# A change to a kernel

A Trainium2 kernel in raw Bass. Each change is traced through the code before it is run; then its result is given, and at the end why.

## The inputs

From the reference program:

~~~python
D_MODEL = 1024
BATCH = 1
SEQ = 512
DEPTH = 1
MEM_LEN = 256
CONV_W = 512
CONV_WIDTH = 3
ATT_HEADS = 8
ATT_DH = 64
ATT_W = ATT_HEADS * ATT_DH
MOBA_BLOCK = 256
MOBA_TOPK = 3
Q_CHUNK = 16
MEM_HEADS = 4
MEM_DH = 128
MEM_W = MEM_HEADS * MEM_DH
NUM_BUCKETS = 32
MAX_EXACT = NUM_BUCKETS // 2
MAX_DISTANCE = 1024
D_FF = 2816
FFN_CONV_WIDTH = 3
N_BRANCHES = 3
RMS_EPS = 1e-6
NEG = -1e30
IN_SPLITS = [CONV_W, CONV_W, CONV_W, ATT_W, ATT_W, ATT_W, MEM_W, D_MODEL, D_MODEL, D_MODEL]
IN_COLS = sum(IN_SPLITS)
IN_OFFSETS = list(np.cumsum(IN_SPLITS)[:-1])
SSD_EXPAND = 2
SSD_D_INNER = SSD_EXPAND * D_MODEL
SSD_HEAD_DIM = 64
SSD_N_HEADS = SSD_D_INNER // SSD_HEAD_DIM
SSD_N_GROUPS = 4
SSD_D_STATE = 128
SSD_CONV = 4
SSD_CHUNK = 128
SSD_CONV_DIM = SSD_D_INNER + 2 * SSD_N_GROUPS * SSD_D_STATE
ATT_HEAD_DIM = 64
ATT_N_HEADS = D_MODEL // ATT_HEAD_DIM
ATT_N_KV = 4
ATT_WINDOW = 128
ATT_BLOCK = 128
ATT_SCALE = ATT_HEAD_DIM ** -0.5
ROPE_THETA = 500000.0
MOE_TOP_K = 2
def setup_inputs(seed=0):
    out = dict(first_inputs(seed))
    for name, value in second_inputs(seed + 1).items():
        if name != "x":
            out[name + "_2"] = value
    return out
def setup_inputs(seed=0):
    import zlib
    import numpy as np
    out = dict(_drawn_inputs(seed))
    spreads = {}
    factors = {'g_mem': 5.799,
     'b_gate': 8.0,
     'ffn_conv_b': 5.062,
     'norm1_g_2': 5.168,
     'conv_b_2': 4.745,
     'ssd_norm_g_2': 6.269,
     'q_norm_g_2': 8.0,
     'k_norm_g_2': 8.0,
     'sinks_2': 64.0,
     'norm2_g_2': 4.455,
     'b_router_group_2': 8.0,
     'b_router_expert_2': 8.0,
     'd_skip_2': 32.673}
    for name, (base, spread) in spreads.items():
        noise = np.random.default_rng([zlib.crc32(name.encode()), seed]).standard_normal(out[name].shape)
        drawn = base * np.exp(spread * noise) if base else spread * noise
        out[name] = __import__('jax').numpy.asarray(drawn.astype(out[name].dtype))
    for name, factor in factors.items():
        out[name] = (out[name] * factor).astype(out[name].dtype)
    return out
~~~

## The kernel

This version passes the check below. Parts that the changes do not touch are left out, as marked.

~~~python
import math
from contextlib import ExitStack
import numpy as np
import concourse.bass as bass
from concourse import mybir
F32 = mybir.dt.float32
F32R = mybir.dt.float32r
BF16 = mybir.dt.bfloat16
I32 = mybir.dt.int32
ACT = mybir.ActivationFunctionType
ALU = mybir.AluOpType
AX = mybir.AxisListType.X
# ... lines 13 to 31 left out
    at, out = 0, {}
# ... lines 33 to 163 left out
    def at(self, name, key=0):
        return (self.sem(name), self.value[name, key]) if self.made else (name, 0)
# ... lines 166 to 171 left out
    def wait_ge(self, sem, value):
        if self.seen.get(id(sem), 0) < value:
            self.seen[id(sem)] = value
            self.i.wait_ge(sem, value)
# ... lines 176 to 181 left out
    def take(self, key, back, at=None):
# ... lines 183 to 200 left out
def two_layers(nc, dram, out):
    ctx = ExitStack()
    with ctx:
# ... lines 204 to 206 left out
        at, tick = ev.at, ev.tick
# ... lines 208 to 229 left out
        def area(off, n):
            return AR[:, off:off + n]
# ... lines 232 to 335 left out
        GUs = [WRo + 8192, WRo, WRo + 12288, WRo + 20480, WRo + 24576, HTo]
# ... lines 337 to 357 left out
        YC = [AR[:, o + 2048 * k:o + 2048 * k + 2048].rearrange("p (j d) -> p j d", j=2)
              for o in GUs[4:6] for k in range(2)]
        IOT, PG = GB[:, 0:512], GB[:, 512:1024]
        YA2 = dram["ya"].rearrange("(t j) d -> t j d", j=2)
        NBLK = 64 * CAP // 128
        END = NBLK - 1
# ... lines 364 to 387 left out
        def tensor(e):
# ... lines 389 to 951 left out
                    e.wait_ge(*at("a_out", ("hr", i, k // 4)))
                    m = e.i.matmul(PS[:, b, 0:72], HR[:, k, 128 * i:128 * i + 128], WR72[:, k, :],
                                   start=k == 0, stop=k == 7)
                m.then_inc(*tick("acc", ("rl", i)))
            for u in range(2):
                for i in range(4):
                    m = last(i, 0, u)
                if u == 0:
                    m.then_inc(*tick("w_read", ("oo0", 0)))
            last(0, 1, 0)
            last(1, 1, 0)
            last(0, 1, 1)
            last(1, 1, 1)
            turned_row(0)
            last(2, 1, 0)
            last(2, 1, 1)
            turned_row(1)
            logits(0)
            last(3, 1, 0).then_inc(*tick("w_read", ("oo1", 0)))
            logits(1)
            turned_row(2)
            last(3, 1, 1, 0, 4)
            logits(2)
            last(3, 1, 1, 4, 8)
            turned_row(3)
            logits(3)
            b, was = banks.take("rank", ("v_out", "pos"), bs[2, 1])
            e.wait_ge(*at(*was))
            for i in range(4):
                for u in range(i + 1):
                    e.wait_ge(*at("v_out", ("v16", i)))
                    m = e.i.matmul(PS[:, b, 64 * i:64 * i + 64], BT16[:, 0:128] if u == i else BT16[:, 128:256],
                                   V16[:, u, :], start=u == 0, stop=u == i)
            m.then_inc(*tick("acc", "rank"))
            b, was = banks.take("count", ("v_out", "cnt"), bs[0, 1])
            e.wait_ge(*at(*was))
            for u in range(4):
                m = e.i.matmul(PS[:, b, 0:64], BT16[:, 128:256], V16[:, u, :], start=u == 0, stop=u == 3)
            m.then_inc(*tick("acc", "count"))
            b, was = banks.take("tab", ("v_out", "tab"), bs[0, 0])
            e.wait_ge(*at(*was))
            for j, (A, B) in enumerate(((A1, B1), (A2, B2))):
                e.wait_ge(*at("v_out", ("pick", j)))
                e.wait_ge(*at("a_out", ("value", 3, j)))
                for q in range(2):
                    for i in range(4):
                        m = e.i.matmul(PS[64 * q:64 * q + 64, b, 0:32], A[:, i, :],
                                       B[:, i, :].rearrange("p (b q) -> p q b", q=2)[:, q, :],
                                       start=i + 4 * j == 0, stop=i + 4 * j == 7)
            m.then_inc(*tick("acc", "tab"))
            b, was = banks.take("wts", ("v_out", "wts"), bs[1, 1])
            e.wait_ge(*at(*was))
            for j, A in enumerate((A1, A2)):
                e.wait_ge(*at("v_out", ("ewt", j)))
                for q in range(2):
                    for i in range(4):
                        m = e.i.matmul(PS[64 * q:64 * q + 64, b, 0:1], A[:, i, :], EWT[:, 4 * q + i, j:j + 1],
                                       start=i + 4 * j == 0, stop=i + 4 * j == 7)
            m.then_inc(*tick("acc", "wts"))
            def turned_rows(blk):
                s = blk % 2
                e.wait_ge(*at(f"gather{s}", blk))
                for hf in range(2):
                    b, was = banks.take(("xt", blk, hf), ("a_out" if hf else "v_out", ("xt", blk, hf)))
                    e.wait_ge(*at(*was))
                    for k in range(4):
                        m = e.i.transpose(PS[:, b, 128 * k:128 * k + 128],
                                          XB[:, s, 512 * hf + 128 * k:512 * hf + 128 * k + 128], ident)
                    m.then_inc(*tick("acc", ("xt", blk, hf)))
            turned_rows(0)
            for blk in range(NBLK):
                s = blk % 2
                xt, hs, hd = cut(XT[:, s, :], 8), HS[:, s, :], cut(HD[:, s, :], 2)
                if blk == END:
                    overflow(e, tensor_more, before_end)
                b, was = banks.take(("gu", blk), ("v_out", ("hm", blk)))
                e.wait_ge(*at(*was))
                e.wait_ge(*at("v_out", ("xt", blk, 0)))
                e.wait_ge(*at("a_out", ("xt", blk, 1)))
                for k in range(8):
# ... lines 1032 to 1039 stand in the diff
                    if blk == 0 and k == 3:
                        m.then_inc(*tick("acc", "gu_half"))
                m.then_inc(*tick("acc", ("gu", blk)))
                if blk + 1 < NBLK:
                    turned_rows(blk + 1)
                b, was = banks.take(("ht", blk), ("v_out", ("hd", blk)))
                e.wait_ge(*at(*was))
                e.wait_ge(*at("v_out", ("hm", blk)))
                for q in range(2):
                    m = e.i.transpose(PS[:, b, 128 * q:128 * q + 128], hs[:, 128 * q:128 * q + 128], ident)
                m.then_inc(*tick("acc", ("ht", blk)))
                b2 = []
                for hf in range(2):
                    b, was = banks.take(("ye", blk, hf), ("a_out" if hf else "v_out", ("ye", blk, hf)))
                    e.wait_ge(*at(*was))
                    b2.append(b)
                e.wait_ge(*at("v_out", ("hd", blk)))
                for hf in range(2):
                    for q in range(2):
                        for j in range(2):
                            n = 2 * blk + j
                            e.wait_ge(*at(f"dn{n % 6}", n))
                            w = cut(area(DNs[n % 6], 2048), 2)
                            m = e.i.matmul(PS[CAP * j:CAP * j + CAP, b2[hf], :], hd[:, q, CAP * j:CAP * j + CAP],
                                           w[:, q, 512 * hf:512 * hf + 512], start=q == 0, stop=q == 1)
                    m.then_inc(*tick("acc", ("dn2", blk, hf)))
            for i in range(4):
                for hf in range(2):
                    b, was = banks.take(("oc", i, hf), ("v_out", ("oc", i, hf)))
                    e.wait_ge(*at(*was))
                    e.wait_ge(*at("v_out", "pg"))
                    e.wait_ge(*at("a_out" if hf else "v_out", ("ye", END, hf)))
                    m = e.i.matmul(PS[:, b, :], PG[:, 128 * i:128 * i + 128], YE[:, END % 2, 512 * hf:512 * hf + 512],
                                   start=True, stop=i == 0)
                    if i == 0:
                        m.then_inc(*tick("acc", ("oc", i, hf)))
                if i:
                    e.wait_ge(*at("a_out", "dg"))
                    e.wait_ge(*at(f"yc{i}"))
                    for hf in range(2):
                        e.i.matmul(ps(("oc", i, hf)), DG[i], YC[i][:, 1, 512 * hf:512 * hf + 512],
                                   start=False, stop=True).then_inc(*tick("acc", ("oc", i, hf)))
        def vector(e):
            def one_lo(e, n):
                p = parts[n]
                e.wait_ge(*at("w_hi", p.key))
                src = area(p.chunk.place + p.off, p.width)
                e.i.tensor_tensor(rounded(p.place + p.width, p.width), src, rounded(p.place, p.width).bitcast(F32), ALU.subtract).then_inc(
                    *tick("w_lo", p.key))
            lows = Feed(one_lo)
            def ahead(name, j):
                lows.upto(e, PART[name, j] + 4)
            def scaled(N, i):
                e.wait_ge(*at("p_out", (N.name, "r", i)))
                e.i.tensor_scalar(N.xn[:, i, :], N.src[:, i, :], N.ss(i), None, ALU.mult).then_inc(
                    *tick("v_out", (N.name, "x", i)))
            def turned(N):
                for k in range(8):
                    e.wait_ge(*at("a_out", (N.name, "h", k)))
                    b = ps((N.name, k))
                    w = 128 * N.n
                    e.i.scalar_tensor_tensor(out=N.lo[k], in0=b[:, 0:w], scalar=cp(N.g, k), in1=N.hi[k].bitcast(F32),
                                             op0=ALU.mult, op1=ALU.subtract).then_inc(*tick("v_out", (N.name, "l", k)))
            def projected_one(name, j, dst, n=512):
                ahead(name, j)
                if j % 2:
                    e.wait_ge(*at("acc", (name, j)))
                    e.i.tensor_copy(dst[:, j, 0:n], ps((name, j))[:, 0:n]).then_inc(*tick("v_out", (name, j)))
            def projected(name, dst):
                for j in range(4):
                    projected_one(name, j, dst)
            def attention_1():
                def maxima(h):
                    s, p = h % 2, h // 2
                    P = PB[:, h % 4, :]
                    nm = col(("nm1", h), 4)
                    for i in (0, 2, 1, 3):
                        n = 128 * (i + 1)
                        u, o = S_BANK[i]
                        Pi = P[:, ROW_AT[i]:ROW_AT[i] + n]
# ... lines 1120 to 1795 left out
            def turned_rows(blk):
                xt = cut(XT[:, blk % 2, :], 8)
                e.wait_ge(*at("acc", ("xt", blk, 0)))
                if blk > 1:
                    e.wait_ge(*at("acc", ("gu", blk - 2)))
# ... lines 1801 to 1853 left out
            for blk in range(NBLK):
                s = blk % 2
                hs, hd, ye = HS[:, s, :], cut(HD[:, s, :], 2), YE[:, s, :]
                if blk == END:
                    overflow(e, vector_more, before_end)
                e.wait_ge(*at("a_out", ("hs", blk)))
                e.i.tensor_tensor(hs, hs, ps(("gu", blk))[:, 256:512], ALU.mult).then_inc(*tick("v_out", ("hm", blk)))
# ... lines 1861 to 1872 left out
                if blk == END - 3:
                    e.wait_ge(*at("acc", ("xt", END - 2, 1)))
                    e.i.memset(XB[:, END % 2, :], 0.0).then_inc(*tick("v_out", "zero"))
                    tk = col("tk", 1)
                    e.i.tensor_copy(tk, IA[:, 128 + END:129 + END]).then_inc(*tick("v_out", "tk"))
# ... lines 1878 to 1898 left out
        def scalar(e):
# ... lines 1900 to 2366 left out
            def turned_rows(blk):
                xt = cut(XT[:, blk % 2, :], 8)
                e.wait_ge(*at("acc", ("xt", blk, 1)))
                if blk > 1:
                    e.wait_ge(*at("acc", ("gu", blk - 2)))
# ... lines 2372 to 2376 left out
            for blk in range(NBLK):
                s = blk % 2
                hs, ye = HS[:, s, :], YE[:, s, :]
                if blk == END - 3:
# ... lines 2381 to 2385 left out
                if blk == END:
                    overflow(e, scalar_more, before_end)
                e.wait_ge(*at("acc", ("gu", blk)))
# ... lines 2389 to 2392 left out
                e.i.activation(hs, ps(("gu", blk))[:, 0:256], ACT.Silu).then_inc(*tick("a_out", ("hs", blk)))
# ... lines 2394 to 2399 left out
        def pool(e):
# ... lines 2401 to 2518 left out
            def gather(blk):
                s = blk % 2
                if blk > 1:
                    e.wait_ge(*at("acc", ("xt", blk - 2, 1)))
                e.i.indirect_dma_start(XB[:, s, :], None, dram["h2d"],
                                       bass.IndirectOffsetOnAxis(ap=IA[:, 128 + blk:129 + blk], axis=0), bounds_check=511,
                                       oob_is_err=False).then_inc(*tick(f"gather{s}", blk, 16))
            for i in range(4):
                e.wait_ge(*at(f"st{i}", "h2"))
            e.wait_ge(*at("v_out", "tok"))
            gather(0)
            gather(1)
            e.wait_ge(*at("tab_out"))
            e.wait_ge(*at("tokid"))
            e.wait_ge(*at("v_out", "slot"))
            for u in range(8):
                e.i.indirect_dma_start(dram["tab"], bass.IndirectOffsetOnAxis(ap=IA[:, 8 + u:9 + u], axis=0),
                                       IA[:, 96 + u:97 + u], None, bounds_check=128 * NOV - 1, oob_is_err=False).then_inc(
                    *tick(f"slot{u}", 0, 16))
            gather(2)
            e.wait_ge(*at("v_out", "bef1"))
            e.i.dma_start(IOT, dram["iota"].to_broadcast([128, 512])).then_inc(*tick("iota", 0, 16))
            for blk in range(NBLK):
                s = blk % 2
                if blk == 1:
                    for u in range(8):
                        e.wait_ge(*at(f"slot{u}"))
                    e.i.dma_start(IA[:, 48:48 + NOV], dram["tab"].rearrange("(b p) o -> p (b o)", p=128)).then_inc(
                        *tick("tab_in", 0, 16))
                if blk == END:
                    overflow(e, pool_more, before_end + (("scatter0", END - 1), ("scatter1", END - 2)))
                    break
                if blk + 3 < END:
                    gather(blk + 3)
                if blk == END - 3:
                    e.wait_ge(*at("v_out", "zero"))
                    e.i.indirect_dma_start(dram["ya"], bass.IndirectOffsetOnAxis(ap=IA[:, 16 + END:17 + END], axis=0),
                                           XB[:, END % 2, :], None, bounds_check=1023, oob_is_err=False).then_inc(
                        *tick("zeros", 0, 16))
                e.wait_ge(*at("v_out", ("ye", blk, 0)))
                e.wait_ge(*at("a_out", ("ye", blk, 1)))
                e.i.indirect_dma_start(dram["ya"], bass.IndirectOffsetOnAxis(ap=IA[:, 16 + blk:17 + blk], axis=0),
                                       YE[:, s, :], None, bounds_check=1023, oob_is_err=False).then_inc(
                    *tick(f"scatter{s}", blk, 16))
                if blk == END - 3:
                    e.wait_ge(*at("zeros"))
                    gather(END)
        def sync(e):
            def one_in(e, n):
                c = chunks[n]
                for was in c.free:
                    e.wait_ge(*at(*was))
                e.i.dma_start(area(c.place, 2048), dram["wpack"][SLOT[c.name], :, 2048 * c.half:2048 * c.half + 2048]).then_inc(
                    *tick(f"w_in{c.slot}", n, 16))
            loads = Feed(one_in)
            def until(name, j):
                p = parts[PART[name, j] + 3]
                loads.upto(e, CHUNK[p.chunk.name, p.chunk.half] + 3)
            for i in range(4):
                e.i.dma_start(X[:, i, :], dram["x"][128 * i:128 * i + 128, :]).then_inc(*tick(f"xin{i}", 0, 16))
            loads.upto(e, 1)
            for i in range(4):
                e.wait_ge(*at(f"xin{i}"))
            until("down4", 3)
            e.wait_ge(*at("acc", ("dn", 3, 1)))
            e.i.dma_start(WD, dram["wdt"]).then_inc(*tick("wdt", 0, 16))
            loads.upto(e, len(chunks))
            def expert_in(s, key, n, dst, lo):
                width = dst.shape[1]
                w = 1024 if 2 <= n < 6 or n >= 2 * END else width
                for c in range(0, width, w):
                    e.i.dma_start(dst[:, c:c + w], wexp[n, :, lo + c:lo + c + w]).then_inc(
                        *tick(s, key if c + w == width else (key, c), 16))
            def gates_in(n):
                if n == 0:
                    e.wait_ge(*at("acc", ("ao", 7)))
                elif n == 5:
                    e.wait_ge(*at("acc", ("oo", 0, 0)))
                elif n == 1:
                    e.wait_ge(*at("w_hi", ("oo1", 1)))
# ... lines 2599 to 2607 stand in the diff
                expert_in(f"dn{n % 6}", n, n, area(DNs[n % 6], 2048), 4096)
            for blk in range(NBLK):
                n, m = 2 * blk, 2 * blk + 1
                if blk == 0:
                    gates_in(n)
                    downs_in(n)
                    gates_in(5)
                    gates_in(m)
                    downs_in(m)
                    e.wait_ge(*at("w_read", ("oo1", 0)))
                    downs_in(4)
                    downs_in(5)
                    continue
                if blk == 1:
                    gates_in(2)
                    downs_in(3)
                    gates_in(4)
                    e.wait_ge(*at("st0", "h2"))
                    e.wait_ge(*at("st1", "h2"))
                    downs_in(2)
                    e.wait_ge(*at("st2", "h2"))
                    gates_in(3)
                    continue
                if blk == 2:
                    continue
                if blk == 3:
                    e.wait_ge(*at("acc", "gu_half"))
                    for x in (n, m):
                        expert_in(f"gu{x % 6}", (x, "half"), x, area(GUs[x % 6], 2048), 0)
                    e.wait_ge(*at("acc", ("gu", 0)))
                    for x in (n, m):
                        expert_in(f"gu{x % 6}", x, x, area(GUs[x % 6] + 2048, 2048), 2048)
# ... lines 2640 to 2646 stand in the diff
                downs_in(m)
            overflow(e, sync_more, before_end)
            for s in range(2):
                e.wait_ge(*at(f"scatter{s}", END - 1 - s))
            e.wait_ge(*at("acc", ("gu", END - 2)))
            for i in range(4):
                e.i.dma_start(YC[i], YA2[128 * i:128 * i + 128]).then_inc(*tick(f"yc{i}", 0, 16))
            for i in range(4):
                e.wait_ge(*at("v_out", ("oc", i, 1)))
                e.i.dma_start(out[128 * i:128 * i + 128, :], X[:, i, :]).then_inc(*tick(f"out{i}", 0, 16))
            for i in range(4):
                e.wait_ge(*at(f"out{i}"))
        xb, xt, hs, hd, ye = XB[:, 0, :], cut(XT[:, 0, :], 8), HS[:, 0, :], cut(HD[:, 0, :], 2), YE[:, 0, :]
        gw, dw = area(GUs[0], 4096), area(DNs[0], 2048)
        lpe, lve, lac = sem("loop_acc"), sem("loop_v_out"), sem("loop_a_out")
        lga, lsc, lgu, ldn = sem("loop_gather"), sem("loop_scatter"), sem("loop_gu"), sem("loop_dn")
        rest_p, rest_s = sem("rest_pool"), sem("rest_sync")
        before_end = (("acc", ("dn2", END - 1, 1)), ("v_out", ("ye", END - 1, 0)), ("a_out", ("ye", END - 1, 1)))
        def tensor_more(e, i):
            e.wait_ge(lga, i * 16 + 16)
            for hf in range(2):
                for k in range(4):
                    m = e.transpose(PS[:, hf, 128 * k:128 * k + 128],
                                    xb[:, 512 * hf + 128 * k:512 * hf + 128 * k + 128], ident)
                m.then_inc(lpe, 1)
            e.wait_ge(lve, i * 6 + 3)
            e.wait_ge(lac, i * 3 + 1)
            e.wait_ge(lgu, i * 16 + 16)
            for k in range(8):
                m = e.matmul(PS[:, 2, :], xt[:, k, :], cut(gw, 8)[:, k, :], start=k == 0, stop=k == 7)
            m.then_inc(lpe, 1)
            e.wait_ge(lve, i * 6 + 4)
            for q in range(2):
                m = e.transpose(PS[:, 3, 128 * q:128 * q + 128], hs[:, 128 * q:128 * q + 128], ident)
            m.then_inc(lpe, 1)
            e.wait_ge(lve, i * 6 + 5)
            e.wait_ge(ldn, i * 16 + 16)
            for hf in range(2):
                for q in range(2):
                    m = e.matmul(PS[:, 4 + hf, :], hd[:, q, :], cut(dw, 2)[:, q, 512 * hf:512 * hf + 512], start=q == 0,
                                 stop=q == 1)
                m.then_inc(lpe, 1)
            e.wait_ge(lve, i * 6 + 6)
            e.wait_ge(lac, i * 3 + 3)
        def vector_more(e, i):
            e.tensor_copy(IA[:, 112:113], IA[:, bass.ds(i + 16 + NBLK, 1)]).then_inc(lve, 1)
            e.tensor_copy(IA[:, 113:114], IA[:, bass.ds(i + 128 + NBLK, 1)]).then_inc(lve, 1)
            e.wait_ge(lpe, i * 6 + 1)
            e.tensor_tensor(xt[:, 0:4, :], cut(PS[:, 0, :], 4), g4, ALU.mult).then_inc(lve, 1)
            e.wait_ge(lac, i * 3 + 2)
            e.tensor_tensor(hs, hs, PS[:, 2, 256:512], ALU.mult).then_inc(lve, 1)
            e.wait_ge(lpe, i * 6 + 4)
            e.tensor_copy(hd, cut(PS[:, 3, 0:256], 2)).then_inc(lve, 1)
            e.wait_ge(lpe, i * 6 + 6)
            e.tensor_copy(ye[:, 0:512], PS[:, 4, :]).then_inc(lve, 1)
            for s, n in ((lpe, 6), (lve, 6), (lac, 3), (lga, 16), (lsc, 16), (lgu, 16), (ldn, 16)):
                e.wait_ge(s, i * n + n)
        def scalar_more(e, i):
            e.wait_ge(lpe, i * 6 + 2)
            for q in range(4):
                m = e.activation(xt[:, 4 + q, :], PS[:, 1, 128 * q:128 * q + 128], ACT.Copy, scale=cp("norm2_g", 4 + q))
            m.then_inc(lac, 1)
            e.wait_ge(lpe, i * 6 + 3)
            e.activation(hs, PS[:, 2, 0:256], ACT.Silu).then_inc(lac, 1)
            e.wait_ge(lpe, i * 6 + 6)
            e.activation(ye[:, 512:1024], PS[:, 5, :], ACT.Copy).then_inc(lac, 1)
        def pool_more(e, i):
            e.wait_ge(lve, i * 6 + 2)
            e.sem_inc(rest_p, 1)
            e.indirect_dma_start(xb, None, dram["h2d"], bass.IndirectOffsetOnAxis(ap=IA[:, 113:114], axis=0),
                                 bounds_check=511, oob_is_err=False).then_inc(lga, 16)
            e.wait_ge(lve, i * 6 + 6)
            e.sem_inc(rest_p, 1)
            e.wait_ge(lac, i * 3 + 3)
            e.sem_inc(rest_p, 1)
            e.indirect_dma_start(dram["ya"], bass.IndirectOffsetOnAxis(ap=IA[:, 112:113], axis=0), ye, None,
                                 bounds_check=1023, oob_is_err=False).then_inc(lsc, 16)
            for s, n in ((lpe, 6), (lve, 6), (lac, 3), (lga, 16), (lsc, 16), (lgu, 16), (ldn, 16)):
                e.wait_ge(s, i * n + n)
                e.sem_inc(rest_p, 1)
# ... lines 2727 to 2889 left out
~~~

## The check

Each version is built for the chip and then run in the instruction-level simulator with its race detector on. The run must end, and the outputs must be finite and agree with the reference within bounds. A version can fail by a data race, a semaphore race, a deadlock, NaN or inf, wrong values, a read of memory that it has not written, or a refusal by the build. The simulator fills memory that was never written with NaN and refuses most reads of bytes that still belong to an earlier tile.

## Change 1, to the kernel above

~~~diff
--- before.py
+++ after.py
@@ -1032,8 +1032,8 @@
                     for j in range(2):
                         n = 2 * blk + j
                         e.wait_ge(*at(f"gu{n % 6}", n))
-                        if blk == END and k == 4:
-                            e.wait_ge(*at(f"gu_rest{j}"))
+                        if blk >= END - 1 and k == 4:
+                            e.wait_ge(*at(f"gu_rest{j}", n))
                         w = cut(area(GUs[n % 6], 4096), 8)
                         m = e.i.matmul(PS[CAP * j:CAP * j + CAP, b, :], xt[:, k, CAP * j:CAP * j + CAP], w[:, k, :],
                                        start=k == 0, stop=k == 7)
@@ -2599,9 +2599,9 @@
                     e.wait_ge(*at("w_lo", ("oo1", 1)))
                 else:
                     e.wait_ge(*at("acc", ("gu", n // 2 - 3) if n > 5 else ("oo", 3, 1)))
-                expert_in(f"gu{n % 6}", n, n, area(GUs[n % 6], 4096 if n < 2 * END else 2048), 0)
+                expert_in(f"gu{n % 6}", n, n, area(GUs[n % 6], 4096 if n < 2 * END - 2 else 2048), 0)
             def rest_in(n):
-                expert_in(f"gu_rest{n % 2}", 0, n, area(GUs[n % 6] + 2048, 2048), 2048)
+                expert_in(f"gu_rest{n % 2}", n, n, area(GUs[n % 6] + 2048, 2048), 2048)
             def downs_in(n):
                 if n > 5:
                     e.wait_ge(*at("acc", ("dn2", n // 2 - 3, 1)))
@@ -2640,7 +2640,7 @@
                 else:
                     gates_in(n)
                     gates_in(m)
-                if blk == END:
+                if blk >= END - 1:
                     rest_in(n)
                     rest_in(m)
                 downs_in(n)
~~~

### Trace

1. Hunks in order.
 - Tensor queue: the mid-matmul wait at `k == 4` now also fires at block END-1. Its key goes from default 0 to `n`, on semaphores `gu_rest0` and `gu_rest1`.
 - `gates_in`: the threshold for loading only the first 2048 columns moves from `2 * END` to `2 * END - 2`. `rest_in` ticks under key `n`, still on `gu_rest{n % 2}`.
 - Sync loop: `rest_in(n)` and `rest_in(m)` now run for END-1 and END.

2. Concrete numbers. The PSUM slices `CAP * j:CAP * j + CAP` with j up to 1 suggest CAP = 64, which would give NBLK = 32 and END = 31; the constant itself is left out, and only parities and distances matter below. Block 30 has n = 60, 61 (slots 0, 1). Block 31 has n = 62, 63 (slots 2, 3). The rest semaphores go by parity, so 60 and 62 share `gu_rest0`, while 61 and 63 share `gu_rest1`.

3. Are all columns of block 30's weights written? `gates_in(60)` writes columns 0..2047 of its slot and `rest_in(60)` writes 2048..4095 from source column 2048. The view `cut(area(GUs[n % 6], 4096), 8)` gives 512 columns per k, so k = 0..3 read the first part and k = 4..7 the second. The tensor queue waits on `gu0` before k = 0 and on `gu_rest0` before k = 4. Coverage is complete.

4. Can the rest load overwrite weights still in use? Slot 0 last held n = 54, block 27. `gates_in(60)` waits `at("acc", ("gu", n // 2 - 3)` = gu 27, ticked on the last of that block's matmuls that read the `GUs` slots. `rest_in(60)` follows on the same sync stream, so it issues after that wait. For 62 the wait is gu 28 on slot 2. That closes both overwrites. The later `YC` loads use slots 4 and 5 after gu END-2 = 29, whose weights are n = 58, 59, so they do not touch the new loads.

5. Key lookup. `at` returns `self.value[name, key]`. Keys 60, 61, 62 and 63 are all ticked by `expert_in(f"gu_rest{n % 2}", n, ...)` and waited under the same `n`. No printed line still asks for key 0. The body of `tick` is left out; the passing use of repeated names such as `gu{n % 6}` with different keys shows that values accumulate per name.

6. Semaphore counts on `gu_rest0`. For n = 60, `w = 1024 if 2 <= n < 6 or n >= 2 * END else width` gives one DMA of 2048 columns, total 16. For n = 62 the width is cut in two, so there are two DMAs, bringing the total to 32 and then 48. Block 30 therefore waits for 16, and block 31 for 48. Formerly only the two pieces of 62 raised it and only their full sum was waited for, so no partial ambiguity existed.

7. Can the DMAs of 62 be in flight before 60's has landed? The sync order is gates 60, gates 61, rest 60, rest 61, downs 60, downs 61, gates 62, gates 63, rest 62, rest 63. The waits between rest 60 and rest 62 are `("dn2", n // 2 - 3, 1)` = dn2 27 and then gu 28. Both are events of blocks 27 and 28. The consumer of rest 60 is block 30, whose wait at k = 4 comes later on the tensor queue. Nothing printed between them waits on `gu_rest0`. So rest 62 can issue while rest 60 is outstanding.

8. Does the queue's order close that? The Trainium skill's DMA page says no: completion is not FIFO per issuing engine, each engine posts its own +1, and two DMAs in flight on one semaphore let a later one's early completions fill the count of an earlier one. Thus the wait for 16 can be met partly by 62's increments while columns of 60 are still missing. The ordinary `gu{n % 6}` semaphores avoid this: the next use, n + 6, waits on acc gu of block n // 2 (for block 3's first halves, on `gu_half` of block 0), after which the earlier wait has been passed. The parity naming has reuse distance one block, against a lead of three.

9. `gu_rest1` repeats the fault for 61 and 63. Deadlock: the waits of step 7 refer only to blocks 27 and 28, and neither depends on the new loads, so no cycle appears. Operands and shapes are the same kinds as before; no space grows.

10. Weighing: the unordered increments are fixed by program structure, so a race detector should object on any schedule. Stale weights read at k = 4 would be the consequence, possible rather than certain, and would rank behind it. The forecast is a semaphore race at block END-1's wait on `gu_rest0`.

Verdict before the run: it fails with a semaphore race (chance of passing: 7 in 100).

### Result

The version failed with a semaphore race.

~~~text
SemaphoreRace: PE (I-12676) waits for semaphore $136 s_gu_rest0 >= 16, which can be met by SP (I-626) (incremented it to 16) and also by SP (I-637) (incremented it to 48): on hardware the wait may pass after either.
~~~

## Trying a fix

Steps 6 to 8 found it: PE (I-12676) waits at END-1 for `s_gu_rest0 >= 16`, met by SP (I-626) at 16 or by SP (I-637), from block END's rest load, at 48. Four loads need four semaphores; `n % 6` follows the slots and separates both parities.

~~~diff
--- before.py
+++ after.py
@@ -1034,5 +1034,5 @@
                         e.wait_ge(*at(f"gu{n % 6}", n))
                         if blk >= END - 1 and k == 4:
-                            e.wait_ge(*at(f"gu_rest{j}", n))
+                            e.wait_ge(*at(f"gu_rest{n % 6}", n))
                         w = cut(area(GUs[n % 6], 4096), 8)
                         m = e.i.matmul(PS[CAP * j:CAP * j + CAP, b, :], xt[:, k, CAP * j:CAP * j + CAP], w[:, k, :],
@@ -2602,5 +2602,5 @@
                 expert_in(f"gu{n % 6}", n, n, area(GUs[n % 6], 4096 if n < 2 * END - 2 else 2048), 0)
             def rest_in(n):
-                expert_in(f"gu_rest{n % 2}", n, n, area(GUs[n % 6] + 2048, 2048), 2048)
+                expert_in(f"gu_rest{n % 6}", n, n, area(GUs[n % 6] + 2048, 2048), 2048)
             def downs_in(n):
                 if n > 5:
~~~

Each of the four consecutive expert numbers gets its own rest semaphore, so each wait counts every increment its semaphore receives: 16 in block END-1 and 32 in block END, whose loads come in two pieces. Loads, slots and waits before reuse stay the same, so no new overwrite or cycle appears. The risk is two more semaphores, likely created on demand by name, or a left-out line that names the old ones. Both seem small. Chance of passing: 92 in 100.

The patched version passed the check.

The run confirms that the four rest loads on four names pass, for both parities; no chip ran the patched version. The patch cures the fault: the change's split load at END-1 stays whole and no order is added, at the price of two more semaphores. "Four loads need four semaphores" is too strong: with two, SP could wait for `("acc", ("gu", END - 1))` before block END's rest loads. The forecast's "created on demand by name" guessed at left-out lines.

## Why change 1 failed

The deciding rule comes from the Trainium skill's DMA page: DMAs in flight on one semaphore can fill each other's count, since each engine posts its own +1. A chip could thus start `k == 4` before all of the second weight half has landed (not run). In the kernel before the change only block END used `gu_rest0` and `gu_rest1`, and waited for their full sums.

The trace in hindsight. Steps 6 to 8 decided it, and they hold. The message's two totals bear out step 5's inference, made with the body of `tick` left out, that counts accumulate per name. CAP = 64 in step 2 was a guess from slices; the finding needs only the parity and the distances. Step 9's claim for `gu_rest1` follows from the same code but the message does not name it; the patched version mends both parities together, so the runs do not test it alone.

To carry over. When a change adds a second DMA load to a semaphore that served one, check each wait that does not count the later load's increments. Before the later load is issued, its queue must wait, directly or through other waits, either for the consumer to have passed that wait or for all the increments that the wait counts. Where neither order is wanted, give the later load its own semaphore.
